# A change to a kernel

A Trainium2 kernel in raw Bass. Each change is traced through the code before it is run; then its result is given, and at the end why.

## The inputs

From the reference program:

~~~python
D_MODEL = 1024
BATCH = 1
SEQ = 256
DEPTH = 1
HEAD_DIM = 64
DIFF_WIDTH = D_MODEL // 2
DIFF_V_DIM = 2 * HEAD_DIM
N_DIFF_HEADS = DIFF_WIDTH // DIFF_V_DIM
MOBA_WIDTH = D_MODEL - DIFF_WIDTH
N_MOBA_HEADS = MOBA_WIDTH // HEAD_DIM
MIX_WIDTH = DIFF_WIDTH + MOBA_WIDTH
DQ_COLS = N_DIFF_HEADS * 2 * HEAD_DIM
DK_COLS = N_DIFF_HEADS * 2 * HEAD_DIM
DV_COLS = N_DIFF_HEADS * DIFF_V_DIM
MQ_COLS = N_MOBA_HEADS * HEAD_DIM
MK_COLS = N_MOBA_HEADS * HEAD_DIM
MV_COLS = N_MOBA_HEADS * HEAD_DIM
IN_WIDTH = DQ_COLS + DK_COLS + DV_COLS + MQ_COLS + MK_COLS + MV_COLS
Q_BLOCK = 128
MOBA_Q_BLOCK = 64
MOBA_BLOCK = 256
MOBA_TOPK = 3
N_BUCKETS = 32
MAX_DISTANCE = 128
N_BIAS_HEADS = N_DIFF_HEADS + N_MOBA_HEADS
N_GROUPS = 4
EXPERTS_PER_GROUP = 8
N_EXPERTS = N_GROUPS * EXPERTS_PER_GROUP
EXPERT_TOPK = 2
EXPERT_FF = D_MODEL // 2
EPS = 1e-6
NEG = -1e30
kernel_name = "hymba_diff_moba_hmoe_block"
_drawn_inputs = setup_inputs
def setup_inputs(seed: int = 0) -> dict:
    key = jax.random.key(seed)
    ks = jax.random.split(key, 24)
    f32 = jnp.float32
    nrm = lambda k, shape, s: jax.random.normal(k, shape, f32) * s
    gain = lambda k, shape: 1.0 + 0.05 * jax.random.normal(k, shape, f32)
    d = D_MODEL
    return {
        "x": nrm(ks[0], (BATCH, SEQ, d), 1.0),
        "c": nrm(ks[1], (BATCH, d), 1.0),
        "w_ada": nrm(ks[2], (DEPTH, d, 6 * d), 0.5 * d ** -0.5),
        "b_ada": nrm(ks[3], (DEPTH, 6 * d), 0.01),
        "pre_mix_gain": gain(ks[4], (DEPTH, d)),
        "post_mix_gain": gain(ks[5], (DEPTH, d)),
        "pre_ffn_gain": gain(ks[6], (DEPTH, d)),
        "post_ffn_gain": gain(ks[7], (DEPTH, d)),
        "w_in": nrm(ks[8], (DEPTH, d, IN_WIDTH), d ** -0.5),
        "lambda_q1": nrm(ks[9], (DEPTH, HEAD_DIM), 0.1),
        "lambda_k1": nrm(ks[10], (DEPTH, HEAD_DIM), 0.1),
        "lambda_q2": nrm(ks[11], (DEPTH, HEAD_DIM), 0.1),
        "lambda_k2": nrm(ks[12], (DEPTH, HEAD_DIM), 0.1),
        "diff_head_gain": gain(ks[13], (DEPTH, DIFF_V_DIM)),
        "w_out": nrm(ks[14], (DEPTH, MIX_WIDTH, d), MIX_WIDTH ** -0.5),
        "rel_bias": nrm(ks[15], (N_BUCKETS, N_BIAS_HEADS), 0.5),
        "w_group": nrm(ks[16], (DEPTH, d, N_GROUPS), d ** -0.5),
        "b_group": nrm(ks[17], (DEPTH, N_GROUPS), 0.01),
        "w_expert": nrm(ks[18], (DEPTH, d, N_EXPERTS), d ** -0.5),
        "b_expert": nrm(ks[19], (DEPTH, N_EXPERTS), 0.01),
        "w_gate": nrm(ks[20], (DEPTH, N_EXPERTS, d, EXPERT_FF), d ** -0.5),
        "w_up": nrm(ks[21], (DEPTH, N_EXPERTS, d, EXPERT_FF), d ** -0.5),
        "w_down": nrm(ks[22], (DEPTH, N_EXPERTS, EXPERT_FF, d), EXPERT_FF ** -0.5),
    }
def setup_inputs(seed=0):
    import zlib
    import numpy as np
    out = dict(_drawn_inputs(seed))
    spreads = {}
    factors = {'post_ffn_gain': 4.15,
     'lambda_q1': 8.0,
     'lambda_k1': 2.767,
     'b_group': 3.262,
     'b_expert': 2.959}
    for name, (base, spread) in spreads.items():
        noise = np.random.default_rng([zlib.crc32(name.encode()), seed]).standard_normal(out[name].shape)
        drawn = base * np.exp(spread * noise) if base else spread * noise
        out[name] = jnp.asarray(drawn.astype(out[name].dtype))
    for name, factor in factors.items():
        out[name] = (out[name] * factor).astype(out[name].dtype)
    return out
~~~

## The kernel

This version passes the check below. Parts that the changes do not touch are left out, as marked.

~~~python
import math
from contextlib import ExitStack
import concourse.bass as bass
from concourse import mybir
P = 128
SEQ, D = 256, 1024
TT = SEQ // P
DC = D // P
HEAD = 64
N_DIFF, N_MOBA = 4, 8
N_BIAS = N_DIFF + N_MOBA
PAIRS = N_DIFF + N_MOBA // 2
N_BUCKETS, MAX_DISTANCE = 32, 128
N_GROUPS, PER_GROUP = 4, 8
N_EXPERTS = N_GROUPS * PER_GROUP
FF = D // 2
FC = FF // P
EPS, NEG = 1e-6, -1e30
LAMBDA_INIT = 0.8 - 0.6 * math.exp(-0.3 * 0)
UW = 2048
# ... lines 21 to 23 left out
HALF = 512
UPE = 6
UPT = 2 * UPE
SLOTS = 64
PASSES = SEQ // SLOTS
TURNS = N_EXPERTS // 2
# ... lines 30 to 48 left out
UNIT_AT = {u: n for n, u in enumerate(UNITS)}
ADA_ORDER = [u for u in UNITS if u[0] == "ada"]
# ... lines 51 to 68 left out
def build(nc, x, c, w_ada, b_ada, pre_mix_gain, post_mix_gain, pre_ffn_gain, post_ffn_gain, w_in,
# ... lines 70 to 72 left out
    ALU, ACT, AX = mybir.AluOpType, mybir.ActivationFunctionType, mybir.AxisListType
    ctx = ExitStack()
    with ctx:
        def sb(name, shape, dt=f32, at=ctx):
            return at.enter_context(nc.sbuf_tensor(name, shape, dt))
        def sem(name):
            return ctx.enter_context(nc.semaphore(name))
        W = [sb(f"W{slot}", [P, UW]) for slot in range(RING)]
        X = sb("X", [P, TT, D])
        Hn = sb("Hn", [P, TT, D])
        G2 = sb("G2", [P, D])
        ident = sb("ident", [P, P])
        ones = sb("ones", [P, P])
        ident16 = sb("ident16", [P, P], bf16)
        slot_no = sb("slot_no", [P, SLOTS])
        num32 = sb("num32", [P, TT, N_EXPERTS])
        gcols = sb("gcols", [P, DC])
        scol = sb("scol", [P, DC])
        shcol = sb("shcol", [P, DC])
        cS = sb("cS", [P, DC])
# ... lines 93 to 99 stand in the diff
        posm = PG[:, :, 0, :].rearrange("p e t -> p t e")
        def gates(part):
            return PG[:, 0:N_EXPERTS, 1 + part, :].rearrange("p e t -> p t e")
        cur = sb("cur", [P, 2, 2, TT])
        cur16 = sb("cur16", [P, 2, 2, 3, TT], bf16)
# ... lines 105 to 112 stand in the diff
        toe = sb("toe", [P, N_BIAS, SEQ], at=early)
        S = sb("S", [P, 2, 2, 3 * P], at=early)
        PT = sb("PT", [P, 2, 3 * P], at=early)
        tabT = sb("tabT", [N_BIAS, N_BUCKETS], at=early)
# ... lines 117 to 122 stand in the diff
        cR, gainR = PT[0:DC, 1, 0:P], PT[0:DC, 1, P:2 * P]
        scaleR, shiftR = PT[0:DC, 1, 2 * P:3 * P], PT[0:DC, 0, 2 * P:3 * P]
        lams = PT[:, 0, 0:4 * HEAD].rearrange("p (n d) -> p n d", n=4)
        early.close()
        sq = MOD[:, 0:D]
        diag = MOD[:, D:2 * D].rearrange("p (n q) -> p n q", n=N_DIFF * TT)
        V = [sb(f"V{n}", [P, UW]) for n in range(len(EVEN_OWN) + 1)]
# ... lines 130 to 143 stand in the diff
        ACC = PS[:, 4:8, :].rearrange("p (t n) f -> p t (n f)", t=TT)
        line_dram = nc.dram_tensor("line_dram", [N_BIAS, 3 * P], f32).ap()
        unit_in = [sem(f"unit_in{s}") for s in range(RING)]
        own_in = {v: sem(f"own_in{v}") for v in TWO_HOMES}
        ada_used, first_used, win_used = sem("ada_used"), sem("first_used"), sem("win_used")
# ... lines 149 to 154 left out
        c_in, ada_b_in, ada_b_rest, pre_gain_in, gain_in, tab_in, lam_in = (
            sem(n) for n in ("c_in", "ada_b_in", "ada_b_rest", "pre_gain_in", "gain_in", "tab_in", "lam_in"))
        router_in, hgain_in, line_out, toe_in = (sem(n) for n in ("router_in", "hgain_in", "line_out", "toe_in"))
        mod_zero, rest_zero, consts, table_set, pool_step = (sem(n) for n in ("mod_zero", "rest_zero", "consts", "table_set", "pool_step"))
        c_silu, mod_mm, mod_row = (sem(n) for n in ("c_silu", "mod_mm", "mod_row"))
        stat_sq, stat_std, stat_inv = sem("stat_sq"), sem("stat_std"), sem("stat_inv")
        h_ready, hT_mm, hT_ready = sem("h_ready"), sem("hT_mm"), sem("hT_ready")
        proj_ready, lam_sum, lam_exp, lam_ready = (sem(n) for n in ("proj_ready", "lam_sum", "lam_exp", "lam_ready"))
        score_mm, score_read, negmax, exp_ready, prob_ready = (sem(n) for n in ("score_mm", "score_read", "negmax", "exp_ready", "prob_ready"))
        pt_mm, pt_ready, pv_mm, y_ready = (sem(n) for n in ("pt_mm", "pt_ready", "pv_mm", "y_ready"))
        sq_mm, rms_ready, inv_rms, diag_ready, rms_mm, ydiff_ready = (
            sem(n) for n in ("sq_mm", "rms_ready", "inv_rms", "diag_ready", "rms_mm", "ydiff_ready"))
        out_mm, x2_ready, logit_mm, dve_step = (sem(n) for n in ("out_mm", "x2_ready", "logit_mm", "dve_step"))
        group_sub, group_exp, pair_sub, pair_exp = (sem(n) for n in ("group_sub", "group_exp", "pair_sub", "pair_exp"))
        gate_turned = sem("gate_turned")
        wout_used = sem("wout_used")
        out_half, y_sq, y_sum, h_half = sem("out_half"), sem("y_sq"), sem("y_sum"), sem("h_half")
        first_onehot, gates_ready, pg_filled = (sem(n) for n in ("first_onehot", "gates_ready", "pg_filled"))
        routed, pos_mm, placed = (sem(n) for n in ("routed", "pos_mm", "placed"))
        unit_used = [sem("even_used"), sem("odd_used")]
# ... lines 175 to 182 stand in the diff
        cur_ready, pass_shift, final_row, stored = sem("cur_ready"), sem("pass_shift"), sem("final_row"), sem("stored")
        final_scaled = sem("final_scaled")
        gained, warm = sem("gained"), sem("warm")
# ... lines 186 to 204 left out
        def more_passes(eng, most, one_pass, p=1):
# ... lines 206 to 247 left out
        def _(sp):
# ... lines 249 to 281 left out
            def fetch(v, odd, e, p=0):
                sp.dma_start(home(odd, v, p)[:], unit_source(e, v // 2)).then_inc(landing(odd, v, p), 16)
            def ready_at_first(v, odd):
                if not in_own(odd, v, 0):
                    wait_reader(BASE + v - RING)
                elif not odd:
# ... lines 288 to 298 stand in the diff
                user = turn - (2 if v in TWO_HOMES else 1)
                sp.wait_ge(unit_used[v % 2], UPE * user + v // 2 + 1)
# ... lines 301 to 329 left out
            for part in range(2 * TT):
                t, cols = part // 2, slice(part % 2 * 512, part % 2 * 512 + 512)
# ... lines 332 to 335 left out
        def _(pool):
            def on_all(row, n):
                return bass.AP(row.tensor, row.offset, [[0, P], [1, n]])
            nc.gpsimd.memset(ones[:], 1.0).then_inc(pool_step, 1)
            nc.gpsimd.memset(epsb[:], EPS).then_inc(consts, 1)
            pool.wait_ge(pool_step, 1)
            nc.gpsimd.affine_select(out=ident[:], in_=ones[:], compare_op=ALU.is_equal, fill=0.0, base=0,
# ... lines 343 to 349 stand in the diff
            nc.gpsimd.memset(S[:, 0, 0, 0:2 * P], 0.0).then_inc(bank_zero, 1)
            nc.gpsimd.memset(MOD[:, 2 * D:], 0.0).then_inc(rest_zero, 1)
            nc.gpsimd.memset(line[:], NEG).then_inc(pool_step, 1)
            pool.wait_ge(pool_step, 2)
            pool.wait_ge(tab_in, 16)
            spread = buckets()
# ... lines 356 to 358 left out
            pool.wait_ge(table_set, len(spread))
# ... lines 360 to 362 left out
            pool.dma_start(toe[:], bass.AP(line_dram.tensor, 0, [[1, P], [3 * P, N_BIAS], [1, SEQ]])).then_inc(toe_in, 16)
# ... lines 364 to 378 stand in the diff
            nc.gpsimd.memset(PG[:, :, 1:4, :], 0.0).then_inc(pg_filled, 1)
            pool.wait_ge(inv_rms, 1)
            n = N_DIFF * TT
# ... lines 382 to 394 stand in the diff
                pool.wait_ge(cur_ready, m)
# ... lines 396 to 404 left out
            def one_pass(p):
                at = TURNS * p
# ... lines 407 to 429 left out
        def _(act):
# ... lines 431 to 519 left out
            transposed(4)
# ... lines 521 to 557 stand in the diff
            def half_root(n, count):
                act.wait_ge(y_sum, count)
                nc.scalar.activation(st[:, n:n + 1], st[:, n:n + 1], ACT.Sqrt, bias=epsb[:], scale=1.0 / D).then_inc(stat_std, 1)
            act.wait_ge(out_mm, 1)
            root_mean(2, OUT[:, 0, :], sq)
            act.wait_ge(x2_ready, 1)
            root_mean(3, X[:, 0, :], sq)
# ... lines 565 to 591 stand in the diff
                    act.wait_ge(scat_mm, TURNS * p)
                def output_high(buf, units):
                    both_used(act, units)
                    nc.scalar.mul(YH[:], PS[:, 2:4, :].rearrange("p b f -> p (b f)"),
# ... lines 596 to 603 stand in the diff
                    both_used(act, n * UPE + 4)
                    nc.scalar.copy(GU[:, FF:2 * FF], PS[:, 1, :]).then_inc(gu_read, 1)
# ... lines 606 to 654 left out
        def _(dve):
            steps = [0]
            def link(ins):
                steps[0] += 1
                ins.then_inc(dve_step, 1)
                dve.wait_ge(dve_step, steps[0])
# ... lines 661 to 770 left out
            nc.vector.reciprocal(st[:, 56:64], st[:, 56:64]).then_inc(inv_rms, 1)
            def scale_diff(half):
                dve.wait_ge(rms_mm, half + 1)
                yd = qkT[:, 2 * half:2 * half + 2, :].rearrange("p h t -> p (h t)")
# ... lines 775 to 792 stand in the diff
                dve.wait_ge(y_sq, n - 3)
                dve.wait_ge(stat_sq, n + 1)
                a = 16 + 2 * (n - 4)
                nc.vector.tensor_tensor(st[:, n:n + 1], st[:, a:a + 1], st[:, a + 1:a + 2], ALU.add).then_inc(y_sum, 1)
            def scaled_out(half):
                dve.wait_ge(stat_sq if half else y_sq, 5 if half else 1)
                cols = row_half(half)
# ... lines 800 to 802 left out
            link(scaled_out(1))
            inverse(4)
            dve.wait_ge(stat_inv, 5)
            for half in range(2):
# ... lines 807 to 857 stand in the diff
            link(nc.vector.tensor_reduce(m2, R[7], AX.X, ALU.max))
            nc.vector.tensor_tensor(d, m2, m1, ALU.subtract).then_inc(pair_sub, 1)
            o2 = first_of(R[7], m2, 8, N_EXPERTS)
            nc.vector.tensor_tensor(m16[:], o1, o2, ALU.add).then_inc(routed, 1)
            dve.wait_ge(pg_filled, 1)
# ... lines 863 to 870 stand in the diff
            nc.vector.tensor_reduce(maxcnt[:], PS[0:1, 1, 64:64 + N_EXPERTS], AX.X, ALU.max).then_inc(placed, 1)
            def gate_parts():
                dve.wait_ge(group_exp, 1)
                link(nc.vector.tensor_reduce(gw, g4(0), AX.X, ALU.add))
# ... lines 875 to 890 left out
            def one_pass(p):
# ... lines 892 to 899 left out
                def last_output(half, done):
                    cols = slice(half * FF, (half + 1) * FF)
# ... lines 902 to 905 left out
                    nc.vector.scalar_tensor_tensor(YL[:, cols], PS[:, 2 + half, :], gcol[:, 1:2], YH[:, cols].bitcast(f32),
                                                   ALU.mult, ALU.subtract).then_inc(yl_ready if half else yl_half, 1)
                def tokens(n, begun):
# ... lines 909 to 915 stand in the diff
                    nc.vector.tensor_tensor(HT[:].rearrange("p k s -> p (k s)"), SG[:].rearrange("p k s -> p (k s)"),
                                            PS[:, 1, :], ALU.mult).then_inc(hid_ready, 1)
# ... lines 918 to 935 left out
            most = most_tokens(dve)
# ... lines 937 to 942 stand in the diff
            dve.wait_ge(final_scaled, 1)
            for t in range(TT):
                inverse(6 + t)
                dve.wait_ge(stat_inv, 7 + t)
                for half in range(2):
                    cols = slice(half * 512, half * 512 + 512)
                    nc.vector.scalar_tensor_tensor(Hn[:, t, cols], Hn[:, t, cols], st[:, 54 + t:55 + t], X[:, t, cols],
                                                   ALU.mult, ALU.add).then_inc(final_row, 1)
        @block.tensor
        def _(pe):
# ... lines 953 to 959 stand in the diff
                last.then_inc(mod_mm, 1)
            def mod_parts(a):
                return [MOD[:, a * D + 512 * b:a * D + 512 * b + 512] for b in range(2)]
# ... lines 963 to 967 left out
            def transpose_h(t, before_h, bank):
                pe.wait_ge(h_ready, before_h + t + 1)
                for half in range(2):
                    for k in range(4):
                        last = nc.tensor.transpose(PS[:, bank + 2 * t + half, k * P:(k + 1) * P],
                                                   Hn[:, t, (4 * half + k) * P:(4 * half + k + 1) * P], ident[:])
                    last.then_inc(hT_mm, 1)
# ... lines 975 to 1092 left out
            def weigh_values(g):
# ... lines 1094 to 1100 left out
                bank = value_bank(g)
                if g < N_DIFF:
                    jobs = [(0, slice(0, P), Hn[:, 0, g * P:(g + 1) * P], Hn[:, 1, g * P:(g + 1) * P])]
                else:
                    jobs = []
                    for m in range(2):
                        c0 = 512 + (2 * (g - N_DIFF) + m) * HEAD
                        jobs.append((m, slice(64 * m, 64 * m + 64), Hn[:, 0, c0:c0 + HEAD], Hn[:, 1, c0:c0 + HEAD]))
                for m, rows, v0, v1 in jobs:
# ... lines 1110 to 1122 stand in the diff
                else:
                    pe.wait_ge(ydiff_ready, half)
                nc.tensor.matmul(PS[:, 7, :], ones[:], diag[:, 4 * half:4 * half + 4, :].rearrange("p n q -> p (n q)"),
                                 start=True, stop=True).then_inc(rms_mm, 1)
# ... lines 1127 to 1160 left out
                return last
# ... lines 1162 to 1188 stand in the diff
            for half in range(2):
                for k in range(4):
                    arrived(("wout", k // 2, 0))
                    wo = W[slot_of(UNIT_AT["wout", k // 2, 0])][:, (k % 2) * D + half * 512:(k % 2) * D + half * 512 + 512]
                    last = nc.tensor.matmul(PS[:, 2 + half, :], qkT[:, output_chunk(k), P:2 * P], wo, start=False, stop=(k == 3))
                last.then_inc(out_mm if half else out_half, 1)
# ... lines 1195 to 1232 stand in the diff
                def gather(n, buf, turn):
# ... lines 1234 to 1281 left out
                def halves_of(which):
# ... lines 1283 to 1294 stand in the diff
                                prepare(n, odd, 3)
                        for which in (0, 1):
# ... lines 1297 to 1302 stand in the diff
                                                        home(odd, unit_of(u, which), p)[:, q * FF:(q + 1) * FF],
                                                        start=(k == 0), stop=(k == DC - 1))
# ... lines 1305 to 1348 left out
                def two(i):
                    for odd in (0, 1):
# ... lines 1351 to 1356 left out
                            prepare(n, odd)
# ... lines 1358 to 1365 stand in the diff
                                down(n - 1, i - 1, 1)
# ... lines 1367 to 1393 left out
~~~

## The check

Each version is built for the chip and then run in the instruction-level simulator with its race detector on. The run must end, and the outputs must be finite and agree with the reference within bounds. A version can fail by a data race, a semaphore race, a deadlock, NaN or inf, wrong values, a read of memory that it has not written, or a refusal by the build. The simulator fills memory that was never written with NaN and refuses most reads of bytes that still belong to an earlier tile. The race detector takes semaphore waits and drains, with what follows from them, as order. Queue order serves between TensorE's matmuls and transposes, except in the row-tile case below; on another engine it does not order a compute instruction's write after an earlier compute instruction's read, whatever the distance. It also counts as data races, when nothing orders them, two engines on one PSUM bank and 32-partition quadrant, reads included; two matmuls from different row tiles of one tiling mode into one bank and quadrant; and two Pool instructions in which different Q7 cores both read or both write the same 16 partitions, the cores being counted from each operand's start partition. A wait on an engine's compute instruction covers its earlier compute instructions. Most reads of SBUF or PSUM bytes last written under another tensor's name are refused, padding included.

## Change 1, to the kernel above

~~~diff
--- before.py
+++ after.py
@@ -93,7 +93,11 @@
         st = sb("st", [P, 64])
         epsb = sb("epsb", [P, 1])
         hgain = sb("hgain", [P, 1])
+        gain2 = sb("gain2", [P, DC])
+        scol2 = sb("scol2", [P, DC])
+        shcol2 = sb("shcol2", [P, DC])
         wr = sb("wr", [P, DC, N_GROUPS + N_EXPERTS])
+        bias = sb("bias", [P, N_GROUPS + N_EXPERTS])
         brow = sb("brow", [1, N_GROUPS + N_EXPERTS])
         LE = N_EXPERTS + 1
         PG = sb("PG", [P, LE, 4, TT])
@@ -105,8 +109,9 @@
         gate16 = sb("gate16", [P, TT, N_EXPERTS], bf16)
         maxcnt = sb("maxcnt", [1, 1], i32)
         rt = sb("rt", [P, 10, TT, N_EXPERTS])
+        wrs = rt[:].rearrange("p a t n -> p (a t n)")[:, 0:DC * (N_GROUPS + N_EXPERTS)].rearrange("p (k n) -> p k n", k=DC)
         logits = sb("logits", [P, TT, N_GROUPS + N_EXPERTS])
-        before16 = sb("before16", [P, P], bf16)
+        upto16 = sb("upto16", [P, P], bf16)
         ones16 = sb("ones16", [P, P], bf16)
         m16 = sb("m16", [P, TT, N_EXPERTS], bf16)
         early = ExitStack()
@@ -117,6 +122,8 @@
         line = sb("line", [N_BIAS, 3 * P], at=early)
         gain = sb("gain", [P, 3, D], at=early)
         before = gain[:, 0, 0:P]
+        upto = gain[:, 0, P:2 * P]
+        modR = gain[:, 2, 0:HALF]
         qkT = sb("qkT", [P, 16, SEQ], at=early)
         MOD = sb("MOD", [P, 6 * D], at=early)
         hT = sb("hT", [P, DC, SEQ], at=early)
@@ -130,14 +137,15 @@
         H3 = sb("H3", [P, 3, TT, D], bf16)
         XT = sb("XT", [P, DC, 2 * SLOTS])
         SG = sb("SG", [P, FC, 2 * SLOTS])
+        V += [sb("V5", [P, UW]), Hn[:].rearrange("p t d -> p (t d)")]
         HT = sb("HT", [P, FC, 2 * SLOTS])
         ST = sb("ST", [P, 2, SEQ], f32r)
         OH = sb("OH", [P, 2, TT, 2 * SLOTS], bf16)
-        V += [sb("V5", [P, UW]), Hn[:].rearrange("p t d -> p (t d)")]
         GU = sb("GU", [P, 2 * FF])
         YH = sb("YH", [P, D], f32r)
         YL = sb("YL", [P, D], f32r)
         gcol = sb("gcol", [P, 2])
+        zeros = SG[:].rearrange("p k s -> p (k s)")[:, 0:256]
         junk = W[0][:, 0:D]
         PS = ctx.enter_context(nc.psum_tensor("PS", [P, 8, 512], f32))
         OUT = PS[:, 0:4, :].rearrange("p (t n) f -> p t (n f)", t=TT)
@@ -175,8 +183,12 @@
         onehot_ready, prep_mm, gather_mm, scatT_ready, xt_act, xt_dve = (
             sem(n) for n in ("onehot_ready", "prep_mm", "gather_mm", "scatT_ready", "xt_act", "xt_dve"))
         gu_read, gt_mm, silu_ready, hid_ready = (sem(n) for n in ("gu_read", "gt_mm", "silu_ready", "hid_ready"))
-        zero_ready, part_ready, rest_ready, h3_ready = (
-            sem(n) for n in ("zero_ready", "part_ready", "rest_ready", "h3_ready"))
+        zero_ready, high_ready, mid_ready, h3_ready = (
+            sem(n) for n in ("zero_ready", "high_ready", "mid_ready", "h3_ready"))
+        rest_ready = [sem(f"rest_ready{t}") for t in range(TT)]
+        mod_strips, strips_out, mod_turned, col2_ready, wrs_ready, bias_mm, bias_ready = (
+            sem(n) for n in ("mod_strips", "strips_out", "mod_turned", "col2_ready", "wrs_ready", "bias_mm", "bias_ready"))
+        hT_low, gain2_in, h0_ready = sem("hT_low"), sem("gain2_in"), sem("h0_ready")
         yh_ready, yl_ready, scat_mm = sem("yh_ready"), sem("yl_ready"), sem("scat_mm")
         gu_half, yh_half, yl_half = sem("gu_half"), sem("yh_half"), sem("yl_half")
         down_half = [sem("even_down_half"), sem("odd_down_half")]
@@ -288,11 +300,12 @@
                     sp.wait_ge(pt_mm, PAIRS)
                     if v > EVEN_OWN[1]:
                         sp.wait_ge(pv_mm, PAIRS)
-                        sp.wait_ge(gained, 2)
+                        sp.wait_ge(gained, 1)
                 elif v == ODD_OWN[0]:
-                    sp.wait_ge(gained, 2)
+                    sp.wait_ge(mod_turned, 1)
                 elif v == ODD_OWN[1]:
-                    sp.wait_ge(h_ready, 2 + TT)
+                    sp.wait_ge(x2_ready, 1 + TT)
+                    sp.wait_ge(mod_mm, 2)
                 else:
                     sp.wait_ge(h3_ready, TT)
             def load_unit(turn, v):
@@ -343,7 +356,9 @@
                                     pattern=[[-1, P]], channel_multiplier=1).then_inc(consts, 1)
             nc.gpsimd.affine_select(out=before, in_=ones[:], compare_op=ALU.is_gt, fill=0.0, base=0,
                                     pattern=[[1, P]], channel_multiplier=-1).then_inc(consts, 1)
-            nc.gpsimd.iota(slot_no[:], pattern=[[1, SLOTS]], base=0, channel_multiplier=0,
+            nc.gpsimd.affine_select(out=upto, in_=ones[:], compare_op=ALU.is_ge, fill=0.0, base=0,
+                                    pattern=[[1, P]], channel_multiplier=-1).then_inc(consts, 1)
+            nc.gpsimd.iota(slot_no[:], pattern=[[1, SLOTS]], base=1, channel_multiplier=0,
                            allow_small_or_imprecise_dtypes=True).then_inc(consts, 1)
             nc.gpsimd.iota(num32[:], pattern=[[0, TT], [1, N_EXPERTS]], base=-64, channel_multiplier=0,
                            allow_small_or_imprecise_dtypes=True).then_inc(consts, 1)
@@ -364,15 +379,18 @@
             pool.wait_ge(unit_in[slot_of(UNIT_AT["win", 5, 1])], 16 * uses_of(UNIT_AT["win", 5, 1]))
             with nc.allow_non_contiguous_dma(reason="router columns"):
                 pool.dma_start(gain[:, 1, :], on_all(post_mix_gain, D)).then_inc(gain_in, 16)
-                pool.dma_start(gain[:, 2, :], on_all(pre_ffn_gain, D)).then_inc(gain_in, 16)
+                pool.dma_start(gain2[:].rearrange("p (h q) -> p h q", h=2),
+                               pre_ffn_gain.rearrange("l (h p q) -> (l p) h q", p=P, h=2)).then_inc(gain2_in, 16)
                 pool.dma_start(G2[:], on_all(post_ffn_gain, D)).then_inc(gain_in, 16)
-                pool.dma_start(wr[:, :, 0:N_GROUPS], w_group[0].rearrange("(k p) n -> p k n", p=P)).then_inc(router_in, 16)
-                pool.dma_start(wr[:, :, N_GROUPS:], w_expert[0].rearrange("(k p) n -> p k n", p=P)).then_inc(router_in, 16)
+                for h in range(2):
+                    for w, cols in ((w_group, slice(0, N_GROUPS)), (w_expert, slice(N_GROUPS, None))):
+                        pool.dma_start(wr[:, 4 * h:4 * h + 4, cols],
+                                       w[0].rearrange("(h p q) n -> h p q n", p=P, h=2)[h]).then_inc(router_in, 16)
                 pool.dma_start(brow[:, 0:N_GROUPS], b_group).then_inc(router_in, 16)
                 pool.dma_start(brow[:, N_GROUPS:], b_expert).then_inc(router_in, 16)
             pool.wait_ge(consts, 2)
             nc.gpsimd.tensor_copy(ident16[:], ident[:]).then_inc(consts, 1)
-            nc.gpsimd.tensor_copy(before16[:], before).then_inc(consts, 1)
+            nc.gpsimd.tensor_copy(upto16[:], upto).then_inc(consts, 1)
             nc.gpsimd.tensor_copy(ones16[:], ones[:]).then_inc(consts, 1)
             nc.gpsimd.memset(PG[:], -1.0).then_inc(pool_step, 1)
             pool.wait_ge(pool_step, 3)
@@ -382,13 +400,21 @@
             nc.gpsimd.tensor_tensor(diag, ident[:].rearrange("p (o q) -> p o q", o=1).to_broadcast([P, n, P]),
                                     st[:, 56:56 + n].rearrange("p (n o) -> p n o", o=1).to_broadcast([P, n, P]),
                                     ALU.mult).then_inc(diag_ready, 1)
-            pool.wait_ge(gain_in, 48)
+            pool.wait_ge(gain_in, 32)
             pool.wait_ge(mod_row, 1)
             nc.gpsimd.tensor_tensor(MOD[:, 2 * D:3 * D], MOD[:, 2 * D:3 * D], gain[:, 1, :], ALU.mult).then_inc(gained, 1)
-            pool.wait_ge(mod_row, 3)
-            nc.gpsimd.tensor_tensor(MOD[:, 4 * D:5 * D], MOD[:, 4 * D:5 * D], gain[:, 2, :], ALU.mult).then_inc(gained, 1)
-            pool.wait_ge(mod_row, 4)
-            nc.gpsimd.tensor_tensor(G2[:], G2[:], MOD[:, 5 * D:], ALU.mult).then_inc(gained, 1)
+            pool.wait_ge(rms_mm, 2)
+            nc.gpsimd.memset(zeros, 0.0).then_inc(zero_ready, 1)
+            pool.wait_ge(stat_inv, 4)
+            nc.gpsimd.tensor_scalar(Hn[:, 0, :], X[:, 0, :], st[:, 51:52], None, ALU.mult).then_inc(h0_ready, 1)
+            pool.wait_ge(h0_ready, 1)
+            pool.wait_ge(high_ready, 1)
+            nc.gpsimd.tensor_tensor(Hn[:, 0, :], Hn[:, 0, :], H3[:, 0, 0, :], ALU.subtract).then_inc(rest_ready[0], 1)
+            for t in range(TT):
+                pool.wait_ge(mid_ready, t + 1)
+                nc.gpsimd.tensor_tensor(H3[:, 2, t, :], Hn[:, t, :], H3[:, 1, t, :], ALU.subtract).then_inc(h3_ready, 1)
+            pool.wait_ge(mod_row, 2)
+            nc.gpsimd.tensor_tensor(G2[:], G2[:], GU[:], ALU.mult).then_inc(gained, 1)
             def column(turn, buf):
                 nc.gpsimd.tensor_copy(cur[:, buf, :, :], PG[:, bass.ds(turn * 2, 2), 0, :]).then_inc(cur_ready, 1)
             def prepare(turn, buf, m, n):
@@ -521,37 +547,25 @@
             outputs(3)
             exps(6)
             projection(11)
-            def mod_row_copy(part):
-                act.wait_ge(mod_mm, part - 1)
-                into = MOD[:, part * D:(part + 1) * D]
-                if part == 4:
-                    nc.scalar.activation(into, PS[:, 0:2, :].rearrange("p b f -> p (b f)"), ACT.Identity,
-                                         bias=ones[:, 0:1]).then_inc(mod_row, 1)
-                else:
-                    nc.scalar.copy(into, PS[:, 0:2, :].rearrange("p b f -> p (b f)")).then_inc(mod_row, 1)
             transposed(5)
             outputs(4)
-            mod_row_copy(2)
+            act.wait_ge(mod_mm, 1)
+            nc.scalar.copy(MOD[:, 2 * D:3 * D], PS[:, 0:2, :].rearrange("p b f -> p (b f)")).then_inc(mod_row, 1)
             exps(7)
             transposed(6)
             outputs(5)
-            mod_row_copy(3)
             transposed(7)
+            act.wait_ge(mod_strips, 4)
+            nc.scalar.copy(modR, PS[:, 0, :]).then_inc(strips_out, 1)
             outputs(6)
             act.wait_ge(sq_mm, 1)
             nc.scalar.activation(st[:, 56:64], PS[:, 7, 0:N_DIFF * TT], ACT.Sqrt, bias=epsb[:],
                                  scale=1.0 / (2 * HEAD)).then_inc(rms_ready, 1)
-            mod_row_copy(4)
             outputs(7)
-            mod_row_copy(5)
-            def h2_transposed(t):
-                for g in (2 * t, 2 * t + 1):
-                    act.wait_ge(hT_mm, g + 1)
-                    nc.scalar.copy(hT[:, 4 * (g % 2):4 * (g % 2) + 4, t * P:(t + 1) * P],
-                                   PS[:, 4 + g, :].rearrange("p (k t) -> p k t", k=4)).then_inc(hT_ready, 1)
-            def first_part(t):
-                act.wait_ge(h_ready, 3 + t)
-                nc.scalar.copy(H3[:, 0, t, :], Hn[:, t, :]).then_inc(part_ready, 1)
+            def x2_transposed(g):
+                act.wait_ge(hT_mm, g + 1)
+                nc.scalar.copy(hT[:, 4 * (g % 2):4 * (g % 2) + 4, g // 2 * P:(g // 2 + 1) * P],
+                               PS[:, 4 + g, :].rearrange("p (k t) -> p k t", k=4)).then_inc(hT_ready, 1)
             def half_square(n, source, half):
                 cols = slice(half * FF, half * FF + FF)
                 nc.scalar.activation(sq[:, cols], source[:, cols], ACT.Square, accum_out=st[:, 16 + n:17 + n]).then_inc(stat_sq if half else y_sq, 1)
@@ -565,27 +579,33 @@
             act.wait_ge(out_half, 1)
             act.wait_ge(stat_sq, 4)
             half_square(0, OUT[:, 1, :], 0)
+            act.wait_ge(stat_inv, 4)
+            nc.scalar.mul(H3[:, 0, 0, :], X[:, 0, :], st[:, 51:52]).then_inc(high_ready, 1)
             act.wait_ge(out_mm, 2)
             half_square(1, OUT[:, 1, :], 1)
             half_root(4, 1)
-            h2_transposed(0)
+            x2_transposed(0)
+            x2_transposed(1)
+            act.wait_ge(bias_mm, 1)
+            nc.scalar.copy(bias[:], PS[:, 1, 0:36]).then_inc(bias_ready, 1)
             act.wait_ge(stat_sq, 5)
             act.wait_ge(x2_ready, 2)
             half_square(2, X[:, 1, :], 0)
             act.wait_ge(x2_ready, 3)
             half_square(3, X[:, 1, :], 1)
             half_root(5, 2)
-            first_part(0)
-            first_part(1)
-            h2_transposed(1)
-            for t in range(TT):
-                act.wait_ge(rest_ready, t + 1)
-                nc.scalar.copy(H3[:, 1, t, :], Hn[:, t, :]).then_inc(part_ready, 1)
+            x2_transposed(3)
+            act.wait_ge(rest_ready[0], 1)
+            nc.scalar.copy(H3[:, 1, 0, :], Hn[:, 0, :]).then_inc(mid_ready, 1)
+            act.wait_ge(rest_ready[1], 1)
+            nc.scalar.copy(H3[:, 1, 1, :], Hn[:, 1, :]).then_inc(mid_ready, 1)
             act.wait_ge(group_sub, 1)
             nc.scalar.activation(rt[:, 0, :, 0:N_GROUPS], rt[:, 0, :, 0:N_GROUPS], ACT.Exp).then_inc(group_exp, 1)
             act.wait_ge(pair_sub, 1)
             nc.scalar.activation(st[:, 44:46], st[:, 44:46], ACT.Exp).then_inc(pair_exp, 1)
             nc.scalar.activation(st[:, 15:16], epsb[:], ACT.Silu).then_inc(warm, 1)
+            act.wait_ge(mod_mm, 2)
+            nc.scalar.copy(GU[:], PS[:, 2:4, :].rearrange("p b f -> p (b f)")).then_inc(mod_row, 1)
             act.wait_ge(pos_mm, 1)
             def one_pass(p):
                 if p:
@@ -596,8 +616,11 @@
                                   gcol[:, buf:buf + 1]).then_inc(yh_ready, 1)
                 def tokens(n):
                     act.wait_ge(gather_mm, n * 2 + 1)
-                    nc.scalar.copy(XT[:, 0:4, :], PS[:, 2, :].rearrange("p (k s) -> p k s", k=4)).then_inc(xt_act, 1)
+                    for k in range(4):
+                        nc.scalar.activation(XT[:, k, :], PS[:, 2, k * P:(k + 1) * P], ACT.Identity,
+                                             bias=shcol2[:, k:k + 1], scale=scol2[:, k:k + 1]).then_inc(xt_act, 1)
                 def gate_half(n):
+                    act.wait_ge(gained, 2)
                     both_used(act, n * UPE + 2)
                     nc.scalar.copy(GU[:, 0:FF], PS[:, 0, :]).then_inc(gu_half, 1)
                 def up_half(n):
@@ -775,18 +798,23 @@
                 nc.vector.scalar_tensor_tensor(yd, yd, hgain[:], PS[:, 7, :], ALU.mult, ALU.mult).then_inc(ydiff_ready, 1)
             scale_diff(0)
             scale_diff(1)
-            dve.wait_ge(gained, 3)
+            dve.wait_ge(mod_turned, 1)
+            dve.wait_ge(gain2_in, 16)
+            turned = PS[:, 0, :].rearrange("p (q a h o) -> p a h q o", q=4, a=2, h=2)
+            nc.vector.tensor_copy(shcol2[:].rearrange("p (h q) -> p h q", h=2), turned[:, 0, :, :, 0]).then_inc(col2_ready, 1)
+            nc.vector.scalar_tensor_tensor(scol2[:].rearrange("p (h q) -> p h q", h=2), turned[:, 1, :, :, 0], 1.0,
+                                           gain2[:].rearrange("p (h q) -> p h q", h=2), ALU.add, ALU.mult).then_inc(col2_ready, 1)
+            dve.wait_ge(col2_ready, 2)
+            dve.wait_ge(router_in, 96)
+            nc.vector.tensor_tensor(wrs, wr[:], scol2[:].rearrange("p (k o) -> p k o", o=1).to_broadcast([P, DC, N_GROUPS + N_EXPERTS]),
+                                    ALU.mult).then_inc(wrs_ready, 1)
+            dve.wait_ge(gained, 1)
             dve.wait_ge(stat_sq, 3)
             link(nc.vector.tensor_tensor(Hn[:, 0, :], OUT[:, 0, :], MOD[:, 2 * D:3 * D], ALU.mult))
             inverse(2)
             dve.wait_ge(stat_inv, 3)
             nc.vector.scalar_tensor_tensor(X[:, 0, :], Hn[:, 0, :], st[:, 50:51], X[:, 0, :], ALU.mult, ALU.add).then_inc(x2_ready, 1)
-            dve.wait_ge(x2_ready, 1)
-            link(nc.vector.tensor_tensor(Hn[:, 0, :], X[:, 0, :], MOD[:, 4 * D:5 * D], ALU.mult))
             inverse(3)
-            dve.wait_ge(stat_inv, 4)
-            nc.vector.scalar_tensor_tensor(Hn[:, 0, :], Hn[:, 0, :], st[:, 51:52], MOD[:, 3 * D:4 * D],
-                                           ALU.mult, ALU.add).then_inc(h_ready, 1)
             def row_half(half):
                 return slice(half * FF, half * FF + FF)
             def row_sum(n):
@@ -807,51 +835,47 @@
                 cols = row_half(half)
                 nc.vector.scalar_tensor_tensor(X[:, 1, cols], Hn[:, 1, cols], st[:, 52:53], X[:, 1, cols],
                                                ALU.mult, ALU.add).then_inc(x2_ready, 1)
-            for half in range(2):
-                cols = row_half(half)
-                dve.wait_ge(x2_ready, 2 + half)
-                link(nc.vector.tensor_tensor(Hn[:, 1, cols], X[:, 1, cols], MOD[:, 4 * D + half * FF:4 * D + half * FF + FF], ALU.mult))
+            dve.wait_ge(hT_mm, 3)
+            nc.vector.tensor_copy(hT[:, 0:4, P:2 * P], PS[:, 6, :].rearrange("p (k t) -> p k t", k=4)).then_inc(hT_low, 1)
             row_sum(5)
             inverse(5)
             dve.wait_ge(stat_inv, 6)
-            for half in range(2):
-                cols = row_half(half)
-                nc.vector.scalar_tensor_tensor(Hn[:, 1, cols], Hn[:, 1, cols], st[:, 53:54], MOD[:, 3 * D + half * FF:3 * D + half * FF + FF],
-                                               ALU.mult, ALU.add).then_inc(h_ready if half else h_half, 1)
-            for t in range(TT):
-                dve.wait_ge(hT_mm, 2 * (t + 1))
-                dve.wait_ge(part_ready, t + 1)
-                nc.vector.tensor_tensor(Hn[:, t, :], Hn[:, t, :], H3[:, 0, t, :], ALU.subtract).then_inc(rest_ready, 1)
-            nc.vector.memset(GU[:, 0:256], 0.0).then_inc(zero_ready, 1)
-            def last_part(t):
-                dve.wait_ge(part_ready, TT + t + 1)
-                nc.vector.tensor_tensor(H3[:, 2, t, :], Hn[:, t, :], H3[:, 1, t, :], ALU.subtract).then_inc(h3_ready, 1)
-            last_part(0)
-            last_part(1)
+            nc.vector.tensor_scalar(H3[:, 0, 1, :], X[:, 1, :], st[:, 53:54], None, ALU.mult).then_inc(high_ready, 1)
+            dve.wait_ge(high_ready, 2)
+            nc.vector.scalar_tensor_tensor(Hn[:, 1, :], X[:, 1, :], st[:, 53:54], H3[:, 0, 1, :], ALU.mult, ALU.subtract).then_inc(rest_ready[1], 1)
             R = [rt[:, k, :, :] for k in range(10)]
             L = logits[:]
             G, E = L[:, :, 0:N_GROUPS], L[:, :, N_GROUPS:]
             g4 = lambda k: rt[:, k, :, 0:N_GROUPS]
             def spread(v, n):
                 return v.rearrange("p (t o) -> p t o", o=1).to_broadcast([P, TT, n])
+            def first_index(vals, most, k, n):
+                b = rt[:, k, :, 0:n]
+                for t in range(TT):
+                    last = nc.vector.scalar_tensor_tensor(b[:, t, :], vals[:, t, :], most[:, t:t + 1], num32[:, t, 0:n], ALU.is_equal, ALU.mult)
+                link(last)
+                link(nc.vector.tensor_reduce(st[:, 46:48], b, AX.X, ALU.min))
             def first_of(vals, most, k, n):
-                a, b = rt[:, k, :, 0:n], rt[:, k + 1, :, 0:n]
-                link(nc.vector.tensor_tensor(a, vals, spread(most, n), ALU.is_equal))
-                link(nc.vector.tensor_tensor(b, a, num32[:, :, 0:n], ALU.mult))
-                link(nc.vector.tensor_reduce(st[:, 46:48], b, AX.X, ALU.min))
+                first_index(vals, most, k, n)
+                a = rt[:, k + 1, :, 0:n]
                 link(nc.vector.tensor_tensor(a, num32[:, :, 0:n], spread(st[:, 46:48], n), ALU.is_equal))
                 return a
             dve.wait_ge(logit_mm, 1)
-            link(nc.vector.tensor_copy(L, PS[:, 0, 0:TT * 36].rearrange("p (t n) -> p t n", t=TT)))
+            dve.wait_ge(bias_ready, 1)
+            for t in range(TT):
+                last = nc.vector.scalar_tensor_tensor(L[:, t, :], PS[:, 0, t * 36:(t + 1) * 36], st[:, 51 + 2 * t:52 + 2 * t], bias[:],
+                                                      ALU.mult, ALU.add)
+            link(last)
             gm, gw, m1, m2, d, t1 = (st[:, a:a + 2] for a in (32, 34, 36, 38, 44, 40))
             link(nc.vector.tensor_reduce(gm, G, AX.X, ALU.max))
             nc.vector.tensor_tensor(g4(0), G, spread(gm, N_GROUPS), ALU.subtract).then_inc(group_sub, 1)
-            gsel = first_of(G, gm, 1, N_GROUPS)
-            link(nc.vector.tensor_scalar(g4(3), gsel, -1.0, -NEG, ALU.add, ALU.mult))
-            link(nc.vector.tensor_tensor(R[4].rearrange("p t (g j) -> p t g j", g=N_GROUPS),
-                                         E.rearrange("p t (g j) -> p t g j", g=N_GROUPS),
-                                         g4(3).rearrange("p t (g o) -> p t g o", o=1).to_broadcast([P, TT, N_GROUPS, PER_GROUP]),
-                                         ALU.add))
+            first_index(G, gm, 1, N_GROUPS)
+            link(nc.vector.tensor_tensor(g4(3), num32[:, :, 0:N_GROUPS], spread(st[:, 46:48], N_GROUPS), ALU.not_equal))
+            for t in range(TT):
+                last = nc.vector.scalar_tensor_tensor(R[4][:, t, :].rearrange("p (g j) -> p g j", g=N_GROUPS),
+                                                      g4(3)[:, t, :].rearrange("p (g o) -> p g o", o=1).to_broadcast([P, N_GROUPS, PER_GROUP]), NEG,
+                                                      E[:, t, :].rearrange("p (g j) -> p g j", g=N_GROUPS), ALU.mult, ALU.add)
+            link(last)
             link(nc.vector.tensor_reduce(m1, R[4], AX.X, ALU.max))
             o1 = first_of(R[4], m1, 5, N_EXPERTS)
             link(nc.vector.scalar_tensor_tensor(R[7], o1, 3.0 * NEG, R[4], ALU.mult, ALU.add))
@@ -863,8 +887,7 @@
             dve.wait_ge(routed, 1)
             dve.wait_ge(pos_mm, 1)
             place = PS[:, 1, 0:TT * N_EXPERTS].rearrange("p (t n) -> p t n", t=TT)
-            link(nc.vector.scalar_tensor_tensor(R[1], place, 1.0, m16[:], ALU.add, ALU.mult))
-            link(nc.vector.tensor_scalar(posm[:, :, 0:N_EXPERTS], R[1], -1.0, None, ALU.add))
+            link(nc.vector.tensor_tensor(posm[:, :, 0:N_EXPERTS], place, m16[:], ALU.mult))
             nc.vector.tensor_tensor(OH[:, 0, :, :].rearrange("p t (e s) -> p t e s", e=2),
                                     slot_no[:].rearrange("p (t e s) -> p t e s", t=1, e=1).to_broadcast([P, TT, 2, SLOTS]),
                                     spread_columns(PG[:, 0:2, 0, :]), ALU.is_equal).then_inc(first_onehot, 1)
@@ -909,7 +932,9 @@
                     if begun:
                         both_used(dve, n * UPE - 2)
                     dve.wait_ge(gather_mm, n * 2 + 2)
-                    nc.vector.tensor_copy(XT[:, 4:8, :], PS[:, 3, :].rearrange("p (k s) -> p k s", k=4)).then_inc(xt_dve, 1)
+                    for k in range(4, 8):
+                        nc.vector.tensor_scalar(XT[:, k, :], PS[:, 3, (k - 4) * P:(k - 3) * P], scol2[:, k:k + 1], shcol2[:, k:k + 1],
+                                                ALU.mult, ALU.add).then_inc(xt_dve, 1)
                 def hidden(n):
                     dve.wait_ge(silu_ready, n + 1)
                     dve.wait_ge(gt_mm, n + 1)
@@ -937,6 +962,7 @@
             one_pass(0)
             more_passes(dve, most, one_pass)
             dve.wait_ge(scat_mm, TURNS)
+            dve.wait_ge(gained, 2)
             nc.vector.tensor_tensor(Hn[:, 1, :], ACC[:, 1, :], G2[:], ALU.mult).then_inc(final_scaled, 1)
             dve.wait_ge(stat_sq, 7)
             link(nc.vector.tensor_tensor(Hn[:, 0, :], ACC[:, 0, :], G2[:], ALU.mult))
@@ -953,7 +979,7 @@
             def arrived(unit):
                 at = UNIT_AT[unit]
                 pe.wait_ge(unit_in[slot_of(at)], 16 * uses_of(at))
-            pe.wait_ge(consts, 5)
+            pe.wait_ge(consts, 6)
             def sum_rows(parts, first_bank):
                 for b, part in enumerate(parts):
                     last = nc.tensor.matmul(PS[:, first_bank + b, :], ones[:], part, start=True, stop=True)
@@ -1110,13 +1136,20 @@
                     nc.tensor.matmul(PS[rows, bank, 0:SEQ], v0, PT[:, m, 0:SEQ], start=True, stop=False)
                     last = nc.tensor.matmul(PS[rows, bank, P:SEQ], v1, PT[:, m, SEQ:3 * P], start=False, stop=True)
                 last.then_inc(pv_mm, 1)
-            def sum_part(a):
+            def sum_part(a, bank):
                 pe.wait_ge(ada_used, DC * (a // 2))
-                if a == 2:
-                    pe.wait_ge(proj_ready, 12)
-                else:
-                    pe.wait_ge(mod_row, a - 2)
-                sum_rows(mod_parts(a), 0)
+                sum_rows(mod_parts(a), bank)
+            def strips():
+                pe.wait_ge(ada_used, 2 * DC)
+                pe.wait_ge(mod_row, 1)
+                for n in range(4):
+                    nc.tensor.matmul(PS[32 * n:32 * n + 32, 0, :], ones[:, 0:32], MOD[:, 3 * D + n * HALF:3 * D + (n + 1) * HALF],
+                                     start=True, stop=True).then_inc(mod_strips, 1)
+            def turn_strips():
+                pe.wait_ge(strips_out, 1)
+                for q in range(4):
+                    last = nc.tensor.transpose(PS[:, 0, q * P:(q + 1) * P], modR[:, q:q + HALF - 3:4], ident[:])
+                last.then_inc(mod_turned, 1)
             def spread_inverse(half):
                 if half == 0:
                     pe.wait_ge(diag_ready, 1)
@@ -1162,27 +1195,27 @@
             def values_out(g):
                 pe.wait_ge(y_ready, N_DIFF + g + 1)
             weigh_values(4)
-            sum_part(2)
+            pe.wait_ge(proj_ready, 12)
+            sum_part(2, 0)
             weigh_values(5)
             transpose_probabilities(6)
             pe.wait_ge(score_read, 2 * PAIRS)
             values_out(4)
             project_out(1, [4], True, False)
-            sum_part(3)
             weigh_values(6)
             transpose_probabilities(7)
+            strips()
             values_out(5)
             project_out(1, [5], False, False)
-            sum_part(4)
             weigh_values(7)
+            turn_strips()
             values_out(6)
             project_out(1, [6], False, False)
-            sum_part(5)
             spread_inverse(0)
             values_out(7)
             project_out(1, [7], False, False)
             spread_inverse(1)
-            pe.wait_ge(mod_row, 4)
+            pe.wait_ge(col2_ready, 2)
             project_out(0, [4, 5, 6, 7], True, False).then_inc(wout_used, 1)
             pe.wait_ge(ydiff_ready, 2)
             project_out(0, [0, 1, 2, 3], False, True)
@@ -1195,38 +1228,49 @@
             def turn_over(n, bank):
                 for i in range(n):
                     nc.tensor.matmul(PS[:, bank, 0:P], ident[:], ident[:], start=True, stop=True)
-            pe.wait_ge(router_in, 64)
-            for t in range(TT):
-                if t:
-                    turn_over(4, 7)
-                    for half, ready, count in ((0, h_half, 1), (1, h_ready, 4)):
-                        pe.wait_ge(ready, count)
-                        for k in range(4):
-                            last = nc.tensor.transpose(PS[:, 6 + half, k * P:(k + 1) * P],
-                                                       Hn[:, 1, (4 * half + k) * P:(4 * half + k + 1) * P], ident[:])
-                        last.then_inc(hT_mm, 1)
-                else:
-                    transpose_h(0, 2, 4)
-                turn_over(1, 1 if t else 7)
-                pe.wait_ge(hT_ready, 2 * (t + 1))
+            def transpose_x2(g):
+                for k in range(4):
+                    at = g % 2 * FF + k
+                    last = nc.tensor.transpose(PS[:, 4 + g, k * P:(k + 1) * P], X[:, g // 2, at:at + FF - 3:4], ident[:])
+                last.then_inc(hT_mm, 1)
+            def logits_of(t):
                 lg = PS[:, 0, t * 36:(t + 1) * 36]
                 for k in range(DC):
-                    nc.tensor.matmul(lg, hT[:, k, t * P:(t + 1) * P], wr[:, k, :], start=(k == 0), stop=False)
-                last = nc.tensor.matmul(lg, ones[0:1, :], brow[0:1, :], start=False, stop=True)
-            last.then_inc(logit_mm, 1)
-            turn_over(9, 3)
-            pe.wait_ge(consts, 8)
+                    last = nc.tensor.matmul(lg, hT[:, k, t * P:(t + 1) * P], wrs[:, k, :], start=(k == 0), stop=(k == DC - 1))
+                return last
+            pe.wait_ge(x2_ready, 1)
+            transpose_x2(0)
+            transpose_x2(1)
+            pe.wait_ge(stat_sq, 3)
+            pe.wait_ge(router_in, 96)
+            for k in range(DC):
+                nc.tensor.matmul(PS[:, 1, 0:36], shcol2[:, k:k + 1].to_broadcast([P, P]), wr[:, k, :], start=(k == 0), stop=False)
+            nc.tensor.matmul(PS[:, 1, 0:36], ones[0:1, :], brow[0:1, :], start=False, stop=True).then_inc(bias_mm, 1)
+            for g in (2, 3):
+                pe.wait_ge(x2_ready, g)
+                transpose_x2(g)
+            pe.wait_ge(wrs_ready, 1)
+            pe.wait_ge(hT_ready, 2)
+            logits_of(0)
+            pe.wait_ge(hT_low, 1)
+            pe.wait_ge(hT_ready, 3)
+            logits_of(1).then_inc(logit_mm, 1)
+            pe.wait_ge(x2_ready, 3)
+            sum_part(5, 2)
+            pe.wait_ge(zero_ready, 1)
+            for b in range(4):
+                nc.tensor.matmul(PS[:, 4 + b, :], ident16[:], zeros.bitcast(bf16), start=True, stop=True)
+            turn_over(4, 1)
+            pe.wait_ge(consts, 9)
             pe.wait_ge(routed, 1)
             m0, m1 = m16[:, 0, :], m16[:, 1, :]
             E = N_EXPERTS
-            nc.tensor.matmul(PS[:, 1, 0:E], before16[:], m0, start=True, stop=True)
+            nc.tensor.matmul(PS[:, 1, 0:E], upto16[:], m0, start=True, stop=True)
             nc.tensor.matmul(PS[:, 1, E:2 * E], ones16[:], m0, start=True, stop=False)
-            nc.tensor.matmul(PS[:, 1, E:2 * E], before16[:], m1, start=False, stop=True)
+            nc.tensor.matmul(PS[:, 1, E:2 * E], upto16[:], m1, start=False, stop=True)
             nc.tensor.matmul(PS[:, 1, 2 * E:3 * E], ones16[:], m0, start=True, stop=False)
             nc.tensor.matmul(PS[:, 1, 2 * E:3 * E], ones16[:], m1, start=False, stop=True).then_inc(pos_mm, 1)
-            pe.wait_ge(zero_ready, 1)
-            for b in range(4):
-                nc.tensor.matmul(PS[:, 4 + b, :], ident16[:], GU[:, 0:256].bitcast(bf16), start=True, stop=True)
+            pe.wait_ge(mod_row, 2)
             turn_over(2, 3)
             pe.wait_ge(h3_ready, TT)
             def one_pass(p):
@@ -1283,12 +1327,9 @@
                     return slice(which * SLOTS, (which + 1) * SLOTS)
                 def gate_up(n, i, odd):
                     late = not (turn_in_pass(i, odd) or p)
-                    pe.wait_ge(xt_act, n + 1)
                     if not late:
                         pe.wait_ge(scatT_ready, n * 3 + 3)
                     for u in range(4):
-                        if u == 1:
-                            pe.wait_ge(xt_dve, n + 1)
                         if u == 3:
                             transpose_gate(n)
                             if late:
@@ -1297,6 +1338,10 @@
                             unit_arrived(pe, i, odd, unit_of(u, which), p)
                         for q in range(4):
                             k = 4 * (u % 2) + q
+                            if u < 2 and late:
+                                pe.wait_ge(xt_dve if u else xt_act, n * 4 + q + 1)
+                            elif u < 2 and q == 0:
+                                pe.wait_ge(xt_dve if u else xt_act, n * 4 + 4)
                             for which in (0, 1):
                                 rows = halves_of(which)
                                 last = nc.tensor.matmul(PS[rows, u // 2, :], XT[:, k, rows],
@@ -1358,8 +1403,8 @@
                         if turn == 2:
                             scatter(n - 2, odd)
                         if turn:
-                            pe.wait_ge(xt_act, n + 1)
-                            pe.wait_ge(xt_dve, n + 1)
+                            pe.wait_ge(xt_act, n * 4 + 4)
+                            pe.wait_ge(xt_dve, n * 4 + 4)
                             if odd:
                                 down(n - 1, i, 0)
                             else:
~~~

### Trace

Step 1. Inventory.
- Buffers: gain2, scol2, shcol2, bias new; wrs aliases rt; before16 becomes upto16; upto and modR lie in gain; V5 moves before HT; zeros aliases SG.
- Semaphores: high_ready, mid_ready, rest_ready[2], strip, column and bias semaphores.
- SP: waits for own homes change.
- Pool: upto, slot base 1, six router DMAs, x2 splitting, G2 product from GU.
- ACT: modR copy, x2 transposes 0, 1, 3, bias copy, GU copy, four XT activations.
- DVE: columns, wrs, residual of t=1, logits with bias, shorter routing, XT scaling.
- PE: strips, turned strips, x2 transposes, bias matmuls, earlier zeros, finer XT waits.

Step 2. Do the columns agree? Strip n sums MOD[3D+512n ...] into partitions 32n..32n+31 of bank 0. Transpose q takes modR[:, q:q+509:4], 128 columns, so PS[p,0,128q+32n] holds element 4p+q of strip n. With n = 2a+h, a=0 is shift and a=1 is scale. Column k=4h+q is feature 512h+4p+q. gain2 and wr use "(h p q)"; transpose_x2 starts at 512h+k, step 4. All match. The removed +1 of part 4 returns as `1.0 ... ALU.add`. Gather's feature order and unit_source are left out.

Step 3. Strips in bank 0: `mod_row` ≥ 1 follows ACT's read of banks 0 and 1. ACT waits mod_strips 4, PE waits strips_out 1, DVE mod_turned 1, and project_out(0) waits col2_ready 2. All four strips use K=128, so there is one row tile.

Step 4. Memory reuse, in bytes from early's start: toe 0, S 12288, PT 18432, tabT 21504, line 21632, gain 23168, qkT 35456, MOD 51840, hT 76416 to 84608. len(EVEN_OWN) is left out. Try 3: V0..V3 end at 32768, H3 to 45056, XT 49152, SG 51200, V5 59392, HT 61440, ST 63488, OH 64512, GU 68608, YH 72704, YL 76800.
modR is 31360..33408. V2 (to 24576) touches only gain[0], whose `upto` copy precedes gained 1 on Pool. V3 touches modR and waits mod_turned, if it is ODD_OWN[0].
With length 4, V3 would be an even home guarded by gained 1 and would meet modR. But then V4 would cover qkT chunks 0 to 3 behind only mod_turned, or gained 2 before the change. The printed waits fit length 3 far better.

Step 5. New V5, 51200..59392, lies on sq (51840..55936). x2_ready 3 alone does not cover ACT's `half_square(3, ...)`, which starts on that same value. Is that a race? The second wait is mod_mm 2. PE reaches sum_part(5) after `pe.wait_ge(hT_ready, 3)`, whose third increment is x2_transposed(3), later on ACT than half_square(3). A wait on an engine's compute instruction covers its earlier compute instructions, so the DMA is ordered.

Step 6. H3[:,0,0,:] is 32768..34816: modR's tail, not qkT. ACT has waited out_half, a PE matmul after turn_strips. H3[:,0,1,:] meets qkT chunks 0 and 1; DVE writes it after stat_inv 6, which follows out_mm 2. zeros at 49152 meets old q/k chunks, read before rms_mm 2. GU meets parts 3 and 4, read by strips before mod_mm 2.

Step 7. high_ready has two producers. Can DVE's increment satisfy Pool's wait for 1? DVE's follows stat_inv 6, hence ACT's half_root(5), hence ACT's own high_ready. The order is fixed. rest_ready is split per tile; mid_ready is ACT only.

Step 8. Pool on Hn[:,0]: stat_inv 4 follows x2_ready 1, the last read of the old content. h0_ready orders product before subtraction; rest_ready[0] then mid_ready 1 order the low part. DVE's Hn[:,1] write follows its own high_ready increment, which covers its earlier reads. H3's high part may come from another engine's rounding; the residual absorbs it.

Step 9. PSUM. Bias matmuls enter bank 1 after stat_sq 3 and x2_ready 1, so both readers of OUT[:,0] are done. turn_over(4,1) follows hT_ready 3, which covers ACT's bias copy. sum_part(5,2) enters banks 2 and 3 after x2_ready 3, past ACT's squares of OUT[:,1] through stat_inv 5. Banks 4 to 7 are zeroed after hT_ready 3 and hT_low 1. The zero operand is 256 fp32, 512 bf16, one bank. Nothing on Pool touches PSUM.

Step 10. The broadcast stationary shcol2 has a zero free step, and partitions still come from dim 0. DVE's scaling takes one PSUM input. wrs needs 8·36=288 of rt's 640 floats; DVE reuses rt only after logit_mm 1.

Step 11. Counts. consts: eps 1, ident 2, before 3, upto 4, slot 5, num 6, then copies 7 to 9; PE waits 6 and 9. Pool's upto copy comes after pool_step 2, whose line memset follows those iotas. router_in 4+2 DMAs = 96. gain_in 32. hT_mm 1..4 feed ACT g=0,1,3 and DVE g=2. gained ends at 2. mod_mm and mod_row both end at 2.

Step 12. Routing. upto gives inclusive positions, so chosen tokens get 1.. and others 0; slots number 1..64. A later pass subtracts, keeping both old and unchosen entries below 1, though the shift lines are hidden. Minimum over equality × (index−64) still finds the first. not_equal × NEG + E masks other groups. Empty slots in XT now hold the shift, finite, and no token scatters from them.

Step 13. XT waits: turn n gives 4 increments each; k=q waits 4n+q+1 when late, otherwise 4n+4. `two` waits 4n+4 before down. GU: Pool reads after mod_row 2, ACT overwrites after gained 2.

Step 14. Cycle check. DVE columns need PE turn_strips, which needs ACT's modR copy, which needs strips, which needs mod_row 1. PE later waits routed, then mod_row 2; ACT's GU copy needs pair_sub and mod_mm 2, both before. Pool's G2 product follows h3_ready, and gate_half waits on it only afterwards. No loop.

Step 15. Nothing printed fails. The riskiest access is the V5 load over sq, closed by mod_mm 2 through hT_ready 3; next is modR under V3, closed by mod_turned if EVEN_OWN has three entries. The forecast is a pass, with the hidden home layout as the main doubt.

Verdict before the run: it passes the check (chance of passing: 80 in 100).

### Result

The version failed with a data race.

~~~text
RaceCondition: Single-core race (core 0)
WRITE(V3) without proper synchronization with prior op READ(gain) which is PE instruction #331, but this WRITE is only synchronized with PE instructions through #330. The current op is SDMA packets on HWDGE queue of SP (qSPDynamicHW) engines 0,1,2,3,4,5,6,7,8,9,10,11,12,13,14,15 (#59 on engine 0).
Prior Instruction I-3716 :  PE Matmult wait:S[strips_out]>=1 out=[dt.float32@PS_set:[[4096, 128], [1, 128]]] in=[dt.float32@ident_set:[[128, 128], [1, 128]], dt.float32@gain_set+2048:[[3072, 128], [4, 128]]] start_tensor_calc=True stop_tensor_calc=True is_transpose=True tile_size=(128, 128) tile_position=(0, 0) 
Current Instruction I-197 :  SP DMACopy wait:S[gained]>=1 out=[dt.float32@V3_set:[[2048, 128], [1, 2048]]] in=[dt.float32@in_w_down_dram_set+786432:[[2048, 128], [1, 2048]]] queue=qSPDynamicHW mode=Copy oob_is_err=True cce_op=AluOpType.bypass single_packet=False ant_dge_precooked=True  update:S[own_in11]+=16
~~~

## Trying a fix

SP's load of V3 waits for `gained` 1, but a PE transpose in `turn_strips` still reads gain+2048, which is `modR`. Step 4 named this overlap and then dismissed it: V3 covers bytes 24576 to 32768 from early's start, `modR` 31360 to 33408. Pool raises `gained` after `mod_row` 1; PE raises `mod_turned` only after `strips()`, ACT's copy into `modR` and four transposes. Nothing orders `gained` 1 after the four transposes. The change put `modR` into gain and lowered this wait from 2 to 1. A repair can add `mod_turned` 1 for even homes beyond EVEN_OWN[1]. `gained` 1 must stay, since V3 also covers gain[:, 1], which Pool reads. The wait on `mod_turned` at ODD_OWN[0] already covers `modR`'s tail. Moving `modR` would reopen other overlaps.

~~~diff
--- before.py
+++ after.py
@@ -302,4 +302,5 @@
                         sp.wait_ge(pv_mm, PAIRS)
                         sp.wait_ge(gained, 1)
+                        sp.wait_ge(mod_turned, 1)
                 elif v == ODD_OWN[0]:
                     sp.wait_ge(mod_turned, 1)
~~~

`mod_turned` sits on the last transpose, so it covers all four reads and, through `strips_out`, ACT's write of `modR`. The new risk is a cycle if SP must first issue something `turn_strips` needs. The old wait for `gained` 2 needed `sum_part(4)` at the same place in PE's order, so that is unlikely. A second race could hide at the odd home over qkT, whose earlier SP waits are left out. Chance of passing: 83 in 100.

The patched version passed the check.

The run confirms that `mod_turned` 1 closes the race without a deadlock; the patched version was not run on a chip. It cures the fault. It likely also orders the load of V2 after `mod_turned` 1, though V2 ends at 24576, below `modR`. The try's "at the same place in PE's order" is not exact: `sum_part(4)` stood before `weigh_values(7)`, and `turn_strips()` stands after it. "Moving `modR` would reopen other overlaps" was not shown: MOD[:, 0:HALF], at 51840..53888, meets no V home, but it is part of `sq`, whose users are partly in left-out lines.

## Why change 1 failed

A load into reused bytes has to be ordered, directly or through other waits, after the last access to those bytes on every engine that uses them; a semaphore raised before such an access does not order it. The message and the code give this rule. Before the change gain[:, 2] was last read by Pool's product, which raised `gained` 2, the count the load waited for. A chip would be exposed too: the Trainium skill's "The Big Picture" page calls unsynchronised concurrent access to the same memory a real hazard.

The trace in hindsight. Step 4 wrote "V3 would be an even home guarded by gained 1 and would meet modR", then dropped it for length 3 on plausibility. The printed names decide it: `range(len(EVEN_OWN) + 1)` followed by `sb("V5", ...)` fits V0 to V4, so length 4. Its counter-argument about V4 over qkT proves nothing: that placement is the same in the starting kernel and in the patched version, and both pass. Its count is also short, since V4 at 32768..40960 reaches qkT chunks 0 to 5.

With length 4 other numbers fall. H3 is 40960..53248. V5 is 59392..67584, over diag's end, part 2 and part 3, not over sq (step 5). In step 6, H3's first high part meets qkT chunks 5 to 7, the second chunks 7 to 9. `zeros`, at 57344, lies in diag, whose last reader is covered by `rms_mm` 2. GU, 72704..76800, meets part 5 and the start of hT, not parts 3 and 4; `mod_mm` 2 covers both. Step 15's "Nothing printed fails" rested on the wrong length.

To carry over. When a change puts a new buffer inside a region that later loads reuse, or relaxes such a load's wait, fix the layout from the printed tensor names and check each overlapping load against the last accesses to the bytes it overwrites. A layout that would race must be refuted by a line, not by plausibility.
